# A change to a kernel

A Trainium2 kernel in Tile. Each change is traced through the code before it is run; then its result is given, and at the end why.

## The inputs

From the reference program:

~~~python
D_MODEL = 1024
BATCH = 1
SEQ = 2048
DEPTH = 1
GRID_W = 64
CTX_LEN = 256
D_MIX = D_MODEL
D_CONV = D_MIX // 2
CONV_W = 3
D_MLSTM = D_MIX - D_CONV
N_HEADS = 4
HEAD_DIM = D_MLSTM // N_HEADS
CHUNK = 128
N_EXPERTS = 16
CAPACITY_FACTOR = 2
D_EXPERT = 1408
N_MOD = 6
EPS = 1e-6
D_PROJ = 3 * D_CONV + 4 * D_MLSTM + 4 * N_HEADS
kernel_name = "hybrid_conv_mlstm_ecmoe_dit"
_drawn_inputs = setup_inputs
def setup_inputs(seed: int = 0) -> dict:
    key = jax.random.key(seed)
    ks = jax.random.split(key, 24)
    def nrm(k, shape, s):
        return jax.random.normal(k, shape, jnp.float32) * s
    d = D_MODEL
    gate_b = jnp.stack([nrm(ks[10], (DEPTH, N_HEADS), 0.1),
                        3.0 + 3.0 * jax.random.uniform(ks[11], (DEPTH, N_HEADS), jnp.float32),
                        nrm(ks[12], (DEPTH, N_HEADS), 0.1),
                        3.0 + 3.0 * jax.random.uniform(ks[13], (DEPTH, N_HEADS), jnp.float32)], axis=1)
    return {
        "x": nrm(ks[0], (BATCH, SEQ, d), 1.0),
        "c": nrm(ks[1], (BATCH, d), 1.0),
        "ctx": nrm(ks[2], (BATCH, CTX_LEN, d), 1.0),
        "c_ctx": nrm(ks[3], (d,), 1.0),
        "w_mod": nrm(ks[4], (DEPTH, d, N_MOD * d), 0.5 * d ** -0.5),
        "b_mod": nrm(ks[5], (DEPTH, N_MOD * d), 0.01),
        "g_norm1": 1.0 + nrm(ks[6], (DEPTH, d), 0.02),
        "g_norm2": 1.0 + nrm(ks[7], (DEPTH, d), 0.02),
        "w_in": nrm(ks[8], (DEPTH, d, D_PROJ), d ** -0.5),
        "w_out": nrm(ks[9], (DEPTH, D_MIX, d), D_MIX ** -0.5),
        "conv_w": nrm(ks[14], (DEPTH, CONV_W, D_CONV), CONV_W ** -0.5),
        "conv_b": nrm(ks[15], (DEPTH, D_CONV), 0.01),
        "gate_b": gate_b,
        "g_head": 1.0 + nrm(ks[16], (DEPTH, N_HEADS, HEAD_DIM), 0.02),
        "w_router": nrm(ks[17], (DEPTH, d, N_EXPERTS), d ** -0.5),
        "w_gate_e": nrm(ks[18], (DEPTH, N_EXPERTS, d, D_EXPERT), d ** -0.5),
        "w_up_e": nrm(ks[19], (DEPTH, N_EXPERTS, d, D_EXPERT), d ** -0.5),
        "w_down_e": nrm(ks[20], (DEPTH, N_EXPERTS, D_EXPERT, d), D_EXPERT ** -0.5),
        "g_final": 1.0 + nrm(ks[21], (d,), 0.02),
    }
def setup_inputs(seed=0):
    import zlib
    import numpy as np
    out = dict(_drawn_inputs(seed))
    spreads = {}
    factors = {'ctx': 23.16,
     'c_ctx': 26.624,
     'b_mod': 3.801,
     'g_norm1': 4.785,
     'g_norm2': 8.0,
     'conv_b': 64.0,
     'g_head': 64.0,
     'g_final': 7.401}
    for name, (base, spread) in spreads.items():
        noise = np.random.default_rng([zlib.crc32(name.encode()), seed]).standard_normal(out[name].shape)
        drawn = base * np.exp(spread * noise) if base else spread * noise
        out[name] = __import__('jax').numpy.asarray(drawn.astype(out[name].dtype))
    for name, factor in factors.items():
        out[name] = (out[name] * factor).astype(out[name].dtype)
    return out
~~~

## The kernel

This version passes the check below. Parts that the changes do not touch are left out, as marked.

~~~python
from contextlib import ExitStack
import concourse.bass as bass
import concourse.tile as tile
from concourse import mybir
from concourse._compat import with_exitstack
from concourse.masks import make_identity
F32 = mybir.dt.float32
F32R = mybir.dt.float32r
BF16 = mybir.dt.bfloat16
I32 = mybir.dt.int32
AF = mybir.ActivationFunctionType
ALU = mybir.AluOpType
AX = mybir.AxisListType
PSUM = bass.MemoryType.PSUM
DRAM = bass.MemoryType.DRAM
P = 128
D = 1024
KD = D // P
SEQ = 2048
NCTX = 256
NH = 4
NE = 16
CAP = 2 * SEQ // NE
DF = 1408
NFT = DF // P
EPS = 1e-6
ROW = 64
NCH = SEQ // P
XW = D + NE
NDV = 4
QO, KO, TO, VO, CO, SO, YO, PKW = 0, 512, 1024, 1536, 2052, 2568, 3080, 3592
@with_exitstack
def kernel_body(ctx, tc, x, c, cx, c_ctx, w_mod, b_mod, g_norm1, g_norm2, w_in, w_out, conv_w, conv_b,
                       gate_b, g_head, w_router, w_gate_e, w_up_e, w_down_e, g_final, out):
    nc = tc.nc
    V, S, G, T = nc.vector, nc.scalar, nc.gpsimd, nc.tensor
# ... lines 37 to 42 left out
    con = ctx.enter_context(tc.tile_pool(name="con", bufs=1))
    tiny = ctx.enter_context(tc.tile_pool(name="tiny", bufs=2))
    wrawp = ctx.enter_context(tc.tile_pool(name="wrawp", bufs=2))
    whip = ctx.enter_context(tc.tile_pool(name="whip", bufs=3))
    dram = ctx.enter_context(tc.tile_pool(name="dram", bufs=1, space=DRAM))
    PK = [dram.tile([P, SO], F32, name=f"PK{i}") for i in range(NCH)]
    PG = [dram.tile([P, PKW - SO], F32, name=f"PG{i}") for i in range(NCH)]
    MR = dram.tile([2, NCH, NH * P], F32, name="MR")
    XN = dram.tile([SEQ, XW], F32, name="XN")
    ACC = dram.tile([SEQ, D], F32, name="ACC")
    ident = con.tile([P, P], F32, name="ident")
    make_identity(nc, ident)
    ones = con.tile([P, P], F32, name="ones")
    V.memset(ones, 1.0)
    Tf = con.tile([P, P], F32, name="Tf")
    G.affine_select(out=Tf, in_=ones, pattern=[[1, P]], compare_op=ALU.is_ge, fill=0.0, base=0, channel_multiplier=-1)
    Tb = con.tile([P, P], F32, name="Tb")
    G.affine_select(out=Tb, in_=ones, pattern=[[-1, P]], compare_op=ALU.is_ge, fill=0.0, base=0, channel_multiplier=1)
    nhalf = con.tile([P, 1], F32, name="nhalf")
    V.memset(nhalf, -0.5)
    sg = con.tile([P, 2 * P], F32, name="sg")
    tbs = con.tile([P, 5, 8], F32, name="tbs")
    stp = con.tile([P, 5, 8], F32, name="stp")
    rowc = con.tile([P, 8], F32, name="rowc")
    def rsqrt(dst, src, scale, n):
        w = tiny.tile([P, n], F32, name="rs_w", tag=f"rs_w{n}")
        G.tensor_scalar(w, src, scale, EPS, op0=ALU.mult, op1=ALU.add)
        G.tensor_tensor(dst, w, nhalf.to_broadcast([P, n]), op=ALU.pow)
    def load_w(src, rows, cols):
        raw = wrawp.tile([P, rows, cols], F32, name="wraw", tag="wraw")
        nc.sync.dma_start(raw, src)
        return raw
    def split_w(raw, rows, cols, after=None):
        hi = whip.tile([P, rows, cols], F32R, name="whi", tag="whi")
        if after is not None:
            S.activation(hi[:, 0, 0:1], after, AF.Copy)
        S.activation(hi, raw, AF.Copy)
        lo = whip.tile([P, rows, cols], F32R, name="wlo", tag="wlo")
        V.tensor_sub(lo, raw, hi.bitcast(F32))
        return hi, lo
    vcol = con.tile([P, 96], F32, name="vcol")
    lc = con.tile([P, KD, 2], F32, name="lc")
    A1 = con.tile([P, KD, 2], F32, name="A1")
    B1 = con.tile([P, KD, 2], F32, name="B1")
    A2 = con.tile([P, KD], F32, name="A2")
    B2 = con.tile([P, KD], F32, name="B2")
    e1B = con.tile([P, NCH, NH], F32, name="e1B")
    wtB = con.tile([P, NCH, NH], F32, name="wtB")
    wra = con.tile([P, KD, NE], F32, name="wra")
    lgc = con.tile([P, NE], F32, name="lgc")
    ml2b = con.tile([P, D], F32, name="ml2b")
    ml5b = con.tile([P, D], F32, name="ml5b")
    def mod_row_bcast(psp, wk, row, q, evac):
        raw = load_w(w_mod[:, row * D + q * 256:row * D + (q + 1) * 256].rearrange("(k p) n -> p k n", p=P), KD, 256)
        acc = wk.tile([P, 256], F32, name="macc", bufs=2)
        V.tensor_scalar(acc, raw[:, 0, :], lc[:, 0, 0:1], None, op0=ALU.mult)
        for k in range(1, KD):
            V.scalar_tensor_tensor(acc, raw[:, k, :], lc[:, k, 0:1], acc, op0=ALU.mult, op1=ALU.add)
        evac(acc)
    UA = con.tile([P, 2, NCH, NH], F32, name="UA")
    BA = con.tile([P, 2, NCH, NH], F32, name="BA")
    WI = con.tile([P, 2, NCH, NH], F32, name="WI")
    FL = con.tile([P, 2, NCH, NH], F32, name="FL")
    UMB = con.tile([P, NCH, NH], F32, name="UMB")
    BLB = con.tile([P, NCH, NH], F32, name="BLB")
    CMB = con.tile([16, 4, P], F32, name="CMB")
    MB = con.tile([P, NCH + 1, NH], F32, name="MB")
    Cb0 = con.tile([P, NH, P + 1], F32, name="Cb0")
    gbb = con.tile([P, 16], F32, name="gbb")
    nc.gpsimd.dma_start(gbb, gate_b.rearrange("o a b -> o (a b)").broadcast_to([P, 16]))
    ghb = con.tile([P, 512], F32, name="ghb")
    nc.gpsimd.dma_start(ghb, g_head.rearrange("o a b -> o (a b)").broadcast_to([P, 512]))
    left, right = ExitStack(), ExitStack()
    def pool(st, name, bufs, **kw):
        return st.enter_context(tc.tile_pool(name=name, bufs=bufs, reuse_waits="tile", **kw))
    if True:
# ... lines 119 to 124 left out
        def prep_x(src, nt, xts=None):
            ssq = tiny.tile([P, 4], F32, name="ssq")
            rst = tiny.tile([P, 4], F32, name="rst")
            if xts is None:
                xts = []
                for t in range(nt):
                    xt = wk.tile([P, D], F32, name="xt", bufs=4)
                    nc.sync.dma_start(xt, src[t * P:(t + 1) * P, :])
                    xts.append(xt)
            for t, xt in enumerate(xts):
                xq = wk.tile([P, D], BF16, name="xq", bufs=1)
# ... lines 136 to 139 left out
        def prep_k(xn, k, s, h, st):
# ... lines 141 to 143 left out
            pt = ptr.tile([P, 512], F32, name="pt", tag="tr")
            for t in range(nt):
                T.transpose(pt[:, t * P:(t + 1) * P], xn[t][:, k * P:(k + 1) * P], ident)
            if ntok == 512 or k % 2 == 0:
                st[0] = hp.tile([P, 512], F32R, name="hhi", tag="hhi")
                st[1] = hp.tile([P, 512], F32R, name="hlo", tag="hlo")
# ... lines 150 to 153 left out
            hf = wl.tile([P, 512], F32, name="hf", bufs=2)
# ... lines 155 to 159 left out
        def prep(src, ntok, s):
            h, st = ([], []), [None, None]
            xn = prep_x(src, ntok // P)
            for k in range(KD):
                prep_k(xn, k, s, h, st)
            return h
        wms = []
        for q in range(4):
            for r in range(2):
                if q == 0:
                    m = (wk.tile([P, KD, 256], F32, name="wm", tag="KT", bufs=1) if r else
                         wrawp.tile([P, KD, 256], F32, name="wm", tag="wraw"))
                else:
                    m = whip.tile([P, KD, 256], F32, name="wm", tag="wlo" if r else "whi")
                wms.append(m)
        vrow = wk.tile([72, P], F32, name="vrow", tag="wkk", bufs=1)
# ... lines 176 to 179 left out
        vrow2 = wk.tile([24, P], F32, name="vrow2", tag="Cst1", bufs=1)
# ... lines 181 to 184 left out
        def wm_load(q):
            for r in range(2):
                o_ = r * D + q * 256
                nc.sync.dma_start(wms[q * 2 + r], w_mod[:, o_:o_ + 256].rearrange("(k p) n -> p k n", p=P))
# ... lines 189 to 194 left out
        for t in range(4):
            xt = wk.tile([P, D], F32, name="xt", bufs=4)
# ... lines 197 to 201 left out
        lcr = wk.tile([16, P], F32, name="lcr", tag="Kt", bufs=2)
        S.activation(lcr, vrow[0:16, :], AF.Silu)
        pv = psm.tile([P, 512], F32, name="pv", tag="sm")
        T.transpose(pv[:, 0:16], lcr, ident[:16, :16])
        V.tensor_copy(lc.rearrange("p k s -> p s k"), pv[:, 0:16].rearrange("p (s k) -> p s k", s=2))
        pv = psm.tile([P, 512], F32, name="pv", tag="sm")
# ... lines 208 to 213 left out
        for q in range(4):
            pmf = psm.tile([P, 512], F32, name="pm", tag="sm")
            pm = pmf[:, 0:8].rearrange("p (r i s) -> p r i s", r=2, i=2)
            for r in range(2):
                pr = pmm.tile([P, 512], F32, name="pr", tag="mm")
                for k in range(KD):
                    T.matmul(pr[:2, :256], lc[:, k, :], wms[q * 2 + r][:, k, :], start=k == 0, stop=k == KD - 1)
                mrow = wk.tile([2, 256], F32, name="mrow", tag="cm" if r else "ur", bufs=1)
# ... lines 222 to 239 left out
        wg = wl.tile([P, KD, 16], F32, name="wg", bufs=1)
        nc.gpsimd.dma_start(wg, w_in[:, 3584:3600].rearrange("(k p) n -> p k n", p=P))
        wgp = wl.tile([P, 2, KD, 32], F32R, name="wgp", bufs=1)
        zr = wl.tile([P, KD, 16], F32, name="zr", bufs=1)
# ... lines 244 to 248 left out
        sel = wl.tile([32, 16], F32, name="sel", bufs=1)
        V.tensor_add(sel, ident[:32, 0:16], ident[:32, 16:32])
        mstate = {}
        def gates(h, nch, blk):
# ... lines 253 to 255 left out
            pg = pmm.tile([P, 512], F32, name="pg", tag="mm")
# ... lines 257 to 259 left out
            gsb = wl.tile([32, 512], F32, name="gsb", tag="hf", bufs=2)
            V.tensor_copy(gsb[:, :ntok], pg[:32, :ntok])
            p2 = psm.tile([P, 512], F32, name="p2", tag="sm")
            for t in range(nch):
                T.matmul(p2[:, t * 16:(t + 1) * 16], gsb[:, t * P:(t + 1) * P], sel, start=True, stop=True)
            Gs = wk.tile([P, 4, 16], F32, name="Gs", bufs=1)
# ... lines 266 to 268 left out
            fv = wk.tile([P, 2, 4, NH], F32, name="fv", bufs=1)
            lf = wk.tile([P, 2, 4, NH], F32, name="lf", bufs=1)
            e = wk.tile([P, 2, 4, NH], F32, name="ge", bufs=1)
# ... lines 272 to 279 left out
            pb = psm.tile([P, 512], F32, name="pb", tag="sm")
# ... lines 281 to 284 left out
            bL = wk.tile([P, 2, 4, NH], F32, name="bL", bufs=1)
            V.tensor_copy(bL[:, :, :nch], pb[:, 2 * nn:4 * nn].rearrange("p (d c h) -> p d c h", d=2, h=NH))
            if blk is None:
                bt = wk.tile([P, 2, 2, NH], F32, name="bt", bufs=1)
                ut = wk.tile([P, 2, 2, NH], F32, name="ut", bufs=1)
# ... lines 290 to 296 left out
            uc = wk.tile([P, 2, 4, NH], F32, name="uc", bufs=1)
            V.tensor_copy(uc[:, :, :nch], ut)
            pu = psm.tile([P, 512], F32, name="pu", tag="sm")
            for d in range(2):
                T.transpose(pu[:nn, d * P:(d + 1) * P], uc[:, d, :nch].rearrange("p c h -> p (c h)"), ident)
            ur = wk.tile([16, 2, P], F32, name="ur", bufs=1)
            V.tensor_copy(ur[:nn], pu[:nn, 0:2 * P].rearrange("p (d t) -> p d t", d=2))
            cm = wk.tile([16, 2, P], F32, name="cm", bufs=1)
            V.tensor_tensor_scan(cm[:nn, 0], ur[:nn, 0], ur[:nn, 0], -3e38, op0=ALU.max, op1=ALU.max)
            V.tensor_tensor_scan(cm[:nn, 1, ::-1], ur[:nn, 1, ::-1], ur[:nn, 1, ::-1], -3e38, op0=ALU.max, op1=ALU.max)
            dg = wk.tile([16, 2, 16], F32, name="dg", bufs=1)
            V.tensor_scalar(dg[:nn, 0, :nn], ident[:nn, :nn], cm[:nn, 0, P - 1:P], None, op0=ALU.mult)
            V.tensor_scalar(dg[:nn, 1, :nn], ident[:nn, :nn], cm[:nn, 1, 0:1], None, op0=ALU.mult)
            pum = psm.tile([P, 512], F32, name="pum", tag="sm")
            for d in range(2):
                T.matmul(pum[:, d * nn:(d + 1) * nn], ones[:nn, :], dg[:nn, d, :nn], start=True, stop=True)
            um = wk.tile([P, 2, 4, NH], F32, name="um", bufs=1)
            V.tensor_copy(um[:, :, :nch], pum[:, :2 * nn].rearrange("p (d c h) -> p d c h", d=2, h=NH))
            res = {}
            def chain(d, mprev, umx, bl):
                Mn = wk.tile([P, 4, NH], F32, name="Mn", bufs=1)
                V.tensor_max(Mn[:, :nch], mprev, umx)
                e1 = wk.tile([P, 4, NH], F32, name=f"e1{d}", bufs=2)
                V.tensor_sub(e1[:, :nch], mprev, Mn[:, :nch])
                S.activation(e1[:, :nch], e1[:, :nch], AF.Exp)
                wt = wk.tile([P, 4, NH], F32, name=f"wt{d}", bufs=2)
                V.tensor_sub(wt[:, :nch], uc[:, d, :nch], Mn[:, :nch])
                S.activation(wt[:, :nch], wt[:, :nch], AF.Exp)
                res[d] = (e1, wt)
            mF = wk.tile([P, 5, NH], F32, name="mF", bufs=2)
# ... lines 327 to 335 left out
            if blk is None:
                mBc = wk.tile([P, 3, NH], F32, name="mBc", bufs=1)
# ... lines 338 to 341 left out
                chain(1, mBc[:, 1:3], um[:, 1, :nch], bL)
                V.tensor_copy(MB[:, NCH], mBc[:, 0])
            else:
                V.tensor_copy(UMB[:, blk * 4:blk * 4 + 4], um[:, 1])
                V.tensor_copy(CMB[:, blk], cm[:, 1])
                mrows(0, blk, mF[:, 0:4], cm[:, 0], wk, psm)
            return res
        def mrows(d, blk, mprev, cmx, wk, psm):
            mp = wk.tile([P, 16], F32, name="mp", bufs=1)
            V.tensor_copy(mp.rearrange("p (c h) -> p c h", h=NH), mprev)
            jk = wk.tile([16, 16], F32, name="jk", bufs=1)
            col = wk.tile([16, 1], F32, name="mcol", bufs=1)
            V.scalar_tensor_tensor(jk, mp[:16], 1.0, ident[:16, :16], op0=ALU.mult, op1=ALU.mult, accum_out=col)
            rm = wk.tile([16, P], F32, name="rm", bufs=2)
            V.tensor_scalar(rm, cmx, col, None, op0=ALU.max)
            nc.scalar.dma_start(MR[d, blk * 4:blk * 4 + 4].rearrange("c (h t) -> (c h) t", h=NH), rm)
            pM = psm.tile([P, 512], F32, name="pM", tag="sm")
            T.transpose(pM[:, :16], rm, ident[:16, :16])
            wi = WI[:, d, blk * 4:blk * 4 + 4].rearrange("p c h -> p (c h)")
            V.tensor_sub(wi, mp, pM[:, :16])
            S.activation(wi, wi, AF.Exp)
            fl = FL[:, d, blk * 4:blk * 4 + 4].rearrange("p c h -> p (c h)")
            V.tensor_tensor(fl, BA[:, d, blk * 4:blk * 4 + 4].rearrange("p c h -> p (c h)"), pM[:, :16], op=ALU.add)
            S.activation(fl, fl, AF.Exp, scale=-1.0)
        def wtile(n0):
            raw = load_w(w_in[:, n0:n0 + 256].rearrange("(k p) n -> p k n", p=P), KD, 256)
            return split_w(raw, KD, 256)
        def wstat(w, i, h, ntok):
            hi, lo = w
            his, los = h
            ps = pmm.tile([P, 512], F32, name="ps", tag="mm")
            for k in range(KD):
                wh = hi[:, k, i * P:(i + 1) * P]
                T.matmul(ps[:, :ntok], wh, his[k], start=k == 0, stop=False)
                T.matmul(ps[:, :ntok], wh, los[k], start=False, stop=False)
                T.matmul(ps[:, :ntok], lo[:, k, i * P:(i + 1) * P], his[k], start=False, stop=k == KD - 1)
            return ps
        def hstat(w, h, t):
            hi, lo = w
            his, los = h
            ps = pmm.tile([P, 512], F32, name="ps", tag="mm")
            for k in range(KD):
                hh = his[k][:, t * P:(t + 1) * P]
                T.matmul(ps[:, :256], hh, hi[:, k, :], start=k == 0, stop=False)
                T.matmul(ps[:, :256], hh, lo[:, k, :], start=False, stop=False)
                T.matmul(ps[:, :256], los[k][:, t * P:(t + 1) * P], hi[:, k, :], start=False, stop=k == KD - 1)
            return ps
        Cst = {}
        def state_update(KT, t, V1, st, d, Kt=None, first=False):
            e1, wt = st
            wkk = wk.tile([P, NH, P], F32, name="wkk", bufs=1)
            V.tensor_tensor(wkk, Kt, wt[:, t].unsqueeze(2).to_broadcast([P, NH, P]), op=ALU.mult)
            if d == 1 and first is False:
                Cn = Cb0
            else:
                Cn = wk.tile([P, NH, P + 1], F32, name=f"Cst{d}", bufs=2 if d == 0 else 1)
            for hp_ in range(2):
                pu = psm.tile([P, 512], F32, name="pU", tag="sm")
                for i in range(2):
                    hh = hp_ * 2 + i
                    T.matmul(pu[:, i * 129:(i + 1) * 129], wkk[:, hh, :], V1[:, hh, :], start=True, stop=True)
                if first:
                    V.tensor_copy(Cn[:, hp_ * 2:hp_ * 2 + 2], pu[:, :258].rearrange("p (h v) -> p h v", h=2))
                else:
                    for i in range(2):
                        hh = hp_ * 2 + i
                        V.scalar_tensor_tensor(Cn[:, hh], Cst[d][:, hh], e1[:, t, hh:hh + 1],
                                               pu[:, i * 129:(i + 1) * 129], op0=ALU.mult, op1=ALU.add)
            Cst[d] = Cn
        def ktok(KT, t):
            pk = ptr.tile([P, 512], F32, name="pk", tag="tr")
            for hh in range(NH):
                T.transpose(pk[:, hh * P:(hh + 1) * P], KT[:, hh, t * P:(t + 1) * P], ident)
            Kt = wk.tile([P, NH, P], F32, name="Kt", bufs=2)
            S.activation(Kt, pk.rearrange("p (h k) -> p h k", h=NH), AF.Copy)
            return Kt
        KTc = wk.tile([P, NH, NCTX], F32, name="KTc", bufs=4, tag="xt")
        V1cc = wk.tile([P, 2, NH, P + 1], F32, name="V1c", bufs=4, tag="xt")
        V1c = [V1cc[:, 0], V1cc[:, 1]]
        for t in range(2):
            V.memset(V1c[t][:, :, P:P + 1], 1.0)
        pl2 = {}
        cbs = [Cb0]
        def loads(ch):
            pk = pl2["w"].tile([P, SO], F32, name="pk", bufs=2)
            nc.sync.dma_start(pk, PK[ch])
            mb = pl2["w"].tile([P, 2, NH, P], F32, name="mb", bufs=2)
            for d in range(2):
                nc.sync.dma_start(mb[:, d].rearrange("p h t -> p (h t)"), MR[d, ch:ch + 1].broadcast_to([P, 512]))
            return pk, mb
        def stage_a(ch, pk, mb):
            Cb = cbs[0]
            qT = pk[:, QO:QO + 512].rearrange("p (h t) -> p h t", h=NH)
            kT = pk[:, KO:KO + 512].rearrange("p (h t) -> p h t", h=NH)
            Kt = pk[:, TO:TO + 512].rearrange("p (h t) -> p h t", h=NH)
            V1 = pk[:, VO:VO + 516].rearrange("p (h t) -> p h t", h=NH)
            Cf = pk[:, CO:CO + 516].rearrange("p (h t) -> p h t", h=NH)
            G.affine_select(out=mb[:, 0], in_=mb[:, 0], pattern=[[0, NH], [1, P]], compare_op=ALU.is_ge, fill=3e38,
                            base=0, channel_multiplier=-1)
            G.affine_select(out=mb[:, 1], in_=mb[:, 1], pattern=[[0, NH], [-1, P]], compare_op=ALU.is_ge, fill=3e38,
                            base=0, channel_multiplier=1)
            for d in range(2):
                for hh in range(NH):
                    S.activation(mb[:, d, hh], mb[:, d, hh], AF.Exp, scale=-1.0, bias=UA[:, d, ch, hh:hh + 1])
            pP = pl2["sm"].tile([P, NH, P], F32, name="pP", tag="sm")
            for hh in range(NH):
                T.matmul(pP[:, hh], kT[:, hh], qT[:, hh], start=True, stop=True)
            for d in range(2):
                V.tensor_tensor(mb[:, d], pP, mb[:, d], op=ALU.mult)
            yield
            num = pl2["w"].tile([P, 2, NH, P + 1], F32, name="num", bufs=2)
            Cd = (Cf, Cb)
            for d in range(2):
                for hp_ in range(2):
                    pa = pl2["ab"].tile([P, 2, P + 1], F32, name="pa", tag="ab")
                    for i in range(2):
                        hh = hp_ * 2 + i
                        T.matmul(pa[:, i], qT[:, hh], Cd[d][:, hh], start=True, stop=True)
                    pb = pl2["ab"].tile([P, 2, P + 1], F32, name="pb", tag="ab")
                    for i in range(2):
                        hh = hp_ * 2 + i
                        T.matmul(pb[:, i], mb[:, d, hh], V1[:, hh], start=True, stop=True)
                        S.activation(num[:, d, hh], pa[:, i], AF.Copy, scale=WI[:, d, ch, hh:hh + 1])
                    V.tensor_tensor(num[:, d, hp_ * 2:hp_ * 2 + 2], num[:, d, hp_ * 2:hp_ * 2 + 2], pb, op=ALU.add)
            den = pl2["w"].tile([P, 2, NH], F32, name="den", bufs=2)
            V.scalar_tensor_tensor(den, num[:, :, :, P], -1.0, num[:, :, :, P], op0=ALU.mult, op1=ALU.max)
            V.tensor_tensor(den, den, FL[:, :, ch], op=ALU.max)
            V.reciprocal(den, den)
            hm = pl2["w"].tile([P, NH, P], F32, name="hm", bufs=2)
            for hh in range(NH):
                V.tensor_scalar(hm[:, hh], num[:, 0, hh, 0:P], den[:, 0, hh:hh + 1], None, op0=ALU.mult)
                V.scalar_tensor_tensor(hm[:, hh], num[:, 1, hh, 0:P], den[:, 1, hh:hh + 1], hm[:, hh],
                                       op0=ALU.mult, op1=ALU.add)
            hs = pl2["w"].tile([P, NH], F32, name="hs", bufs=2)
            for hh in range(NH):
                S.activation(num[:, 0, hh, 0:P], hm[:, hh], AF.Square, accum_out=hs[:, hh:hh + 1])
            hr = pl2["w"].tile([P, NH], F32, name="hr", bufs=2)
            rsqrt(hr, hs, 1.0 / P, NH)
            yield
            if ch > 0:
                wkk = pl2["w"].tile([P, NH, P], F32, name="wkk", bufs=1)
                V.tensor_tensor(wkk, Kt, wtB[:, ch].unsqueeze(2).to_broadcast([P, NH, P]), op=ALU.mult)
                Cn = pl2["w"].tile([P, NH, P + 1], F32, name="Cn", bufs=2)
                for hp_ in range(2):
                    pu = pl2["ab"].tile([P, 2, P + 1], F32, name="pu", tag="ab")
                    for i in range(2):
                        hh = hp_ * 2 + i
                        T.matmul(pu[:, i], wkk[:, hh], V1[:, hh], start=True, stop=True)
                    for i in range(2):
                        hh = hp_ * 2 + i
                        V.scalar_tensor_tensor(Cn[:, hh], Cb[:, hh], e1B[:, ch, hh:hh + 1], pu[:, i],
                                               op0=ALU.mult, op1=ALU.add)
                cbs[0] = Cn
            yield hm, hr, pk
        for blk in range(4):
            KT = wk.tile([P, NH, 512], F32, name="KT", bufs=1)
            for j in range(2):
                w = wtile(2048 + j * 256)
                if blk == 0:
                    for i in range(2):
                        ps = wstat(w, i, hc, NCTX)
                        S.activation(KTc[:, j * 2 + i, :], ps[:, :NCTX], AF.Copy)
                for i in range(2):
                    ps = wstat(w, i, h, 512)
                    S.activation(KT[:, j * 2 + i, :], ps, AF.Copy)
            if blk == 0:
                pv = psm.tile([P, 512], F32, name="pv", tag="sm")
                T.transpose(pv[:, :24], vrow2, ident[:24, :24])
                V.tensor_copy(vcol[:, 72:96], pv[:, :24])
            V1s = [wk.tile([P, NH, P + 1], F32, name="V1", bufs=4) for _ in range(4)]
            for j in range(2):
                w = wtile(2560 + j * 256)
                if blk == 0:
                    for t in range(2):
                        ps = hstat(w, hc, t)
                        V.tensor_copy(V1c[t][:, j * 2:j * 2 + 2, 0:P], ps[:, :256].rearrange("p (h v) -> p h v", h=2))
                for t in range(4):
                    if j == 0:
                        V.memset(V1s[t][:, :, P:P + 1], 1.0)
                    ps = hstat(w, h, t)
                    V.tensor_copy(V1s[t][:, j * 2:j * 2 + 2, 0:P], ps[:, :256].rearrange("p (h v) -> p h v", h=2))
            if blk == 0:
                gc = gates(hc, 2, None)
            gl = gates(h, 4, blk)
            if blk == 0:
                for d in range(2):
                    for n, t in enumerate((0, 1) if d == 0 else (1, 0)):
                        state_update(KTc, t, V1c[t], gc[d], d, Kt=ktok(KTc, t), first=n == 0)
            for j in range(2):
                w = wtile(1536 + j * 256)
                for i in range(2):
                    ps = wstat(w, i, h, 512)
                    qt = wl.tile([P, 512], F32, name="qt", tag="hf", bufs=2)
                    S.activation(qt, ps, AF.Copy, scale=P ** -0.5)
                    for t in range(4):
                        o_ = QO + (j * 2 + i) * P
                        nc.scalar.dma_start(PK[blk * 4 + t][:, o_:o_ + P], qt[:, t * P:(t + 1) * P])
            for t in range(4):
                ch = blk * 4 + t
                st = nc.scalar
                st.dma_start(PK[ch][:, CO:CO + 516], Cst[0].rearrange("p h v -> p (h v)"))
                Kt = ktok(KT, t)
                if ch < NCH - 1:
                    state_update(KT, t, V1s[t], gl[0], 0, Kt=Kt)
                st.dma_start(PK[ch][:, TO:TO + 512], Kt.rearrange("p h k -> p (h k)"))
                st.dma_start(PK[ch][:, VO:VO + 516], V1s[t].rearrange("p h k -> p (h k)"))
                st.dma_start(PK[ch][:, KO:KO + 512].rearrange("p (h t) -> p h t", h=NH), KT[:, :, t * P:(t + 1) * P])
            if blk == 3:
                V.scalar_tensor_tensor(A2, A2, 1.0, vcol[:, 72:80], op0=ALU.add, op1=ALU.mult)
                for hh in range(NH):
                    V.tensor_tensor_scan(MB[:, NCH - 1::-1, hh], UMB[:, ::-1, hh], BLB[:, ::-1, hh], MB[:, NCH, hh:hh + 1],
                                         op0=ALU.max, op1=ALU.add)
                MnB = wk.tile([P, NCH, NH], F32, name="MnB", bufs=1)
# ... lines 555 to 561 left out
                wr = wk.tile([P, KD, NE], F32, name="wr", bufs=1)
                nc.sync.dma_start(wr, w_router[0].rearrange("(k p) e -> p k e", p=P))
                V.tensor_tensor(wra, wr, A2.unsqueeze(2).to_broadcast([P, KD, NE]), op=ALU.mult)
                b2r = wk.tile([P, KD, P], F32, name="b2r", tag="xt", bufs=4)
                V.tensor_copy(b2r, B2.unsqueeze(2).to_broadcast([P, KD, P]))
                pcr = psm.tile([P, 512], F32, name="pcr", tag="sm")
# ... lines 568 to 573 left out
                pl2["sm"] = pool(right, "p2sm", 1, space=PSUM, side="right")
                ahead = [list(stage_a(NCH - 1, *loads(NCH - 1)))[-1]]
            hnext = prep(x[(blk + 1) * 512:(blk + 2) * 512], 512, 0) if blk < 3 else None
            row = blk + 2
            def mod_tile(q, row=row):
                def ev_b(acc, dst=(ml2b if row == 2 else ml5b), q=q):
                    pq = pmm.tile([P, 512], F32, name="pq", tag="mm")
                    bq = wl.tile([1, 256], F32, name="bq", bufs=2)
                    nc.gpsimd.dma_start(bq, b_mod[0:1, row * D + q * 256:row * D + (q + 1) * 256])
                    T.matmul(pq[:, :256], ones, acc, start=True, stop=False)
                    T.matmul(pq[:, :256], ones[0:1, :], bq, start=False, stop=True)
                    S.activation(dst[:, q * 256:(q + 1) * 256], pq[:, :256], AF.Copy)
                def ev_c(acc, dst=(B2 if row == 3 else A2), q=q, v0=(40 if row == 3 else 48)):
                    pq = pmm.tile([P, 512], F32, name="pq", tag="mm")
                    for i in range(2):
                        T.matmul(pq[:, i:i + 1], acc[:, i * P:(i + 1) * P], ones[:, 0:1], start=True, stop=True)
                    V.tensor_tensor(dst[:, q * 2:q * 2 + 2], vcol[:, v0 + q * 2:v0 + q * 2 + 2], pq[:, 0:2], op=ALU.add)
                mod_row_bcast(psm, wl, row, q, ev_b if row in (2, 5) else ev_c)
            for j in range(2):
                mod_tile(j)
                w = wtile(3072 + j * 256)
                for t in range(4):
                    so = wl.tile([P, 256], F32, name="so", bufs=2)
# ... lines 597 to 601 left out
            for j in range(2):
# ... lines 603 to 605 left out
                for i in range(2):
                    ps = wstat(w, i, h, 512)
                    cst = wl.tile([P, 512], F32, name="cs", bufs=2)
# ... lines 609 to 612 left out
                for i in range(2):
# ... lines 614 to 616 left out
                    y = wl.tile([P, 512], F32, name="y", bufs=2)
# ... lines 618 to 636 left out
    if True:
# ... lines 638 to 640 left out
        def loads_b(ch):
            pg = wk.tile([P, PKW - SO], F32, name="pg", bufs=2)
            nc.sync.dma_start(pg, PG[ch])
            xt = wk.tile([P, D], F32, name="xt", bufs=2)
            nc.sync.dma_start(xt, x[ch * P:(ch + 1) * P, :])
            return pg, xt
        def stage_b(ch, hm, hr, pk, pg, xt):
            so = pg[:, :512]
            yc = pg[:, 512:].rearrange("p (h t) -> p h t", h=NH)
            for hh in range(NH):
                V.scalar_tensor_tensor(hm[:, hh], hm[:, hh], hr[:, hh:hh + 1], so[:, hh * P:(hh + 1) * P],
                                       op0=ALU.mult, op1=ALU.mult)
            yh = wk.tile([P, KD, P], F32R, name="yh", bufs=2)
            yl = wk.tile([P, KD, P], F32R, name="yl", bufs=2)
            S.activation(yh[:, 0:4], yc, AF.Copy)
            V.tensor_sub(yl[:, 0:4], yc, yh.bitcast(F32)[:, 0:4])
            pt = ptr.tile([P, NH, P], F32, name="pt", tag="tr")
            for hh in range(NH):
                T.transpose(pt[:, hh], hm[:, hh], ident)
            S.activation(yh[:, 4:8], pt, AF.Copy)
            V.tensor_sub(yl[:, 4:8], pt, yh.bitcast(F32)[:, 4:8])
            x2 = wk.tile([P, D], F32, name="x2", bufs=2)
            for half in range(2):
                po = pop.tile([P, 512], F32, name="po", tag="po")
                if half:
                    yield x2
                wsl = slice(half * 512, (half + 1) * 512)
                for n_, k in enumerate((4, 5, 6, 7, 0, 1, 2, 3)):
                    if half and n_ == 4:
                        yield x2
                    T.matmul(po, yh[:, k], woh[k][:, wsl], start=n_ == 0, stop=False)
                    T.matmul(po, yh[:, k], wol[k][:, wsl], start=False, stop=False)
                    T.matmul(po, yl[:, k], woh[k][:, wsl], start=False, stop=n_ == KD - 1)
                V.tensor_tensor(x2[:, wsl], po, xt[:, wsl], op=ALU.add)
            nc.scalar.dma_start(ACC[ch * P:(ch + 1) * P, :], x2)
            xs = wk.tile([P, XW], F32, name="xs", bufs=3)
            ss = wk.tile([P, 1], F32, name="ss", bufs=2)
            S.activation(xs[:, :D], x2, AF.Square, accum_out=ss)
            sr = wk.tile([P, 1], F32, name="sr", bufs=2)
            rsqrt(sr, ss, 1.0 / D, 1)
            V.tensor_scalar(xs[:, :D], x2, sr, None, op0=ALU.mult)
            yield xs, x2, sr
        def c_half(xT, x2, half):
            pt = ptr.tile([P, NH, P], F32, name="pt", tag="tr")
            for i in range(4):
                k = half * 4 + i
                T.transpose(pt[:, i], x2[:, k * P:(k + 1) * P], ident)
            if half:
                V.tensor_copy(xT[:, 4:8], pt)
            else:
                S.activation(xT[:, 0:4], pt, AF.Copy)
        def stage_c(ch, xs, sr, xT, tail=None):
            pl = ptr.tile([P, 512], F32, name="pl", tag="tr")
            for half in range(2):
                if half and tail is not None:
                    tail()
                for k in range(half * 4, half * 4 + 4):
                    T.matmul(pl[:, :NE], xT[:, k], wra[:, k], start=k == 0, stop=k == KD - 1)
            lg = wk.tile([P, NE], F32, name="lg", bufs=2)
            V.scalar_tensor_tensor(lg, pl[:, :NE], sr, lgc, op0=ALU.mult, op1=ALU.add)
            nm = wk.tile([P, 1], F32, name="nm", bufs=2)
            V.tensor_reduce(nm, lg, axis=AX.X, op=ALU.max, negate=True)
            sm = wk.tile([P, 1], F32, name="sm", bufs=2)
            S.activation(lg, lg, AF.Exp, bias=nm, accum_out=sm)
            V.reciprocal(sm, sm)
            V.tensor_scalar(xs[:, D:XW], lg, sm, None, op0=ALU.mult)
            nc.scalar.dma_start(XN[ch * P:(ch + 1) * P, :], xs)
            return xs
        def stage_d(ch, xs):
            pt = ptr.tile([P, NH, P], F32, name="pt", tag="tr")
            T.transpose(pt[:NE, 0], xs[:, D:XW], ident)
            if ch < 2:
                V.tensor_copy(sg[:NE, ch * P:(ch + 1) * P], pt[:NE, 0])
                return
            at = wk.tile([NE, P], F32, name="at", bufs=2)
            V.tensor_copy(at, pt[:NE, 0])
            nc.scalar.dma_start(sg[(ch // 2) * NE:(ch // 2 + 1) * NE, (ch % 2) * P:(ch % 2 + 1) * P], at)
        tbi = wk.tile([P, 8], I32, name="tbi", bufs=1)
        G.iota(tbi, pattern=[[1, 8]], base=0, channel_multiplier=0)
        q8 = wk.tile([P, 8], F32, name="q8", bufs=1)
        V.tensor_copy(q8, tbi)
        for i in range(5):
            V.tensor_scalar(tbs[:, i], q8, float(8 ** (4 - i)), None, op0=ALU.mult)
            V.memset(stp[:, i], float(8 ** (4 - i)))
        V.memset(rowc[:, 0:NDV + 1], float(SEQ - CAP))
        V.memset(rowc[:, NDV + 1:8], float(SEQ - 2 * CAP))
        bl, slt = Tf, Tb
        dfi = wk.tile([P, P], I32, name="dfi", bufs=1)
        G.iota(dfi, pattern=[[1, P]], base=P, channel_multiplier=-1)
        V.tensor_scalar(dfi, dfi, NE - 1, None, op0=ALU.bitwise_and)
        V.tensor_scalar(bl, dfi, 0.0, None, op0=ALU.is_equal)
        G.affine_select(out=slt, in_=bl, pattern=[[1, P]], compare_op=ALU.is_gt, fill=0.0, base=0, channel_multiplier=-1)
        woh, wol = {}, {}
        for n_, k2 in enumerate((2, 3, 0, 1)):
            raw = load_w(w_out[k2 * 2 * P:(k2 + 1) * 2 * P, :].rearrange("(k p) n -> p k n", p=P), 2, D)
            if n_ < 3:
                hi = whip.tile([P, 2, D], F32R, name="whi", tag="whi")
                lo = whip.tile([P, 2, D], F32R, name="wlo", tag="wlo")
            else:
                hi = wk.tile([P, 2, D], F32R, name="whi3", bufs=1)
                lo = wk.tile([P, 2, D], F32R, name="wlo3", bufs=1)
            V.tensor_mul(raw, raw, ml2b.unsqueeze(1).to_broadcast([P, 2, D]))
            S.activation(hi, raw, AF.Copy)
            V.tensor_sub(lo, raw, hi.bitcast(F32))
            woh[2 * k2], woh[2 * k2 + 1] = hi[:, 0], hi[:, 1]
            wol[2 * k2], wol[2 * k2 + 1] = lo[:, 0], lo[:, 1]
        ra, rb = ahead[0], None
        def new_xT():
            return wk.tile([P, KD, P], F32, name="xT", bufs=1)
        rc = None
        for ch in range(NCH - 2, -1, -1):
            ga = stage_a(ch, *loads(ch))
            next(ga)
            if rc is not None:
                stage_d(ch + 3, rc)
            if rb is not None:
                xT = new_xT()
                c_half(xT, rb[1], 0)
                c_half(xT, rb[1], 1)
            gb = stage_b(ch + 1, *ra, *loads_b(ch + 1))
            next(gb)
            next(ga)
            next(gb)
            nb = next(gb)
            if rb is not None:
                rc = stage_c(ch + 2, rb[0], rb[2], xT)
            ra, rb = next(ga), nb
        gb = stage_b(0, *ra, *loads_b(0))
        next(gb)
        stage_d(2, rc)
        xT = new_xT()
        c_half(xT, rb[1], 0)
        c_half(xT, rb[1], 1)
        x2 = next(gb)
        rc = stage_c(1, rb[0], rb[2], xT)
        xT = new_xT()
        c_half(xT, x2, 0)
        nb = next(gb)
        stage_d(1, rc)
        rc = stage_c(0, nb[0], nb[2], xT, tail=lambda: c_half(xT, x2, 1))
        stage_d(0, rc)
    left.close()
    right.close()
    lst = ctx.enter_context(tc.tile_pool(name="lst", bufs=1, reuse_waits="tile"))
    AH = lst.tile([P, 2, 8, NE], BF16, name="AHi")
    RB = lst.tile([P, NE, 16, 4], BF16, name="RB")
    i128 = lst.tile([P, P], BF16, name="i128")
    with tc.tile_pool(name="rt", bufs=1, reuse_waits="tile") as rt, tc.tile_pool(name="rtp", bufs=2, space=PSUM, reuse_waits="tile") as rtp:
        i128i = rt.tile([P, P], I32, name="i128i")
        G.iota(i128i, pattern=[[1, P]], base=1, channel_multiplier=0)
        G.tensor_copy(i128, i128i)
        jci = rt.tile([P, 2, 8, 2], I32, name="jci")
        G.iota(jci[:, :, :, 0], pattern=[[1, 2], [2, 8]], base=0, channel_multiplier=0)
        G.iota(jci[:, :, :, 1], pattern=[[0, 2], [0, 8]], base=0, channel_multiplier=1)
        jpc = rt.tile([P, 2, 8, 2], BF16, name="jpc")
        G.tensor_copy(jpc, jci)
        cnt = rt.tile([P, 8], F32, name="cnt")
        V.memset(cnt, 0.0)
        jks = [rt.tile([P, 2 * P], BF16, name=f"jk{q}") for q in range(1, 8)]
        js = rt.tile([P, 8], F32, name="js")
        nj = rt.tile([P, 1], F32, name="nj")
        def select(key, first):
            cand = rt.tile([P, 8], F32, name="cand", bufs=3)
            V.tensor_scalar(cand, tbs[:, 0], first - 0.5, None, op0=ALU.add)
            for i in range(5):
                for q in range(1, NDV + 1):
                    V.tensor_scalar(jks[q - 1], key, cand[:, q:q + 1], 0.0, op0=ALU.is_lt, op1=ALU.add,
                                    accum_out=cnt[:, q:q + 1])
                for q in range(NDV + 1, 8):
                    S.activation(jks[q - 1], key, AF.Sign, scale=-1.0, bias=cand[:, q:q + 1], accum_out=cnt[:, q:q + 1])
                ct = rt.tile([P, 8], F32, name="ctb", bufs=2)
                if i < 4:
                    G.tensor_scalar(ct, tbs[:, i + 1], cand[:, 0:1], None, op0=ALU.add)
                else:
                    G.tensor_scalar(ct, cand[:, 0:1].to_broadcast([P, 8]), 0.5, None, op0=ALU.add)
                pn = rtp.tile([P, 512], F32, name="pn", tag="pn")
                T.matmul(pn[:, :8], bl, cnt, start=True, stop=True)
                V.scalar_tensor_tensor(js[:, 1:8], pn[:, 1:8], 1.0, rowc[:, 1:8], op0=ALU.mult, op1=ALU.is_le, accum_out=nj)
                cand = rt.tile([P, 8], F32, name="cand", bufs=3)
                V.scalar_tensor_tensor(cand, stp[:, i], nj, ct, op0=ALU.mult, op1=ALU.add)
            return cand[:, 0:1]
        sgi = sg.bitcast(I32)
        ki = rt.tile([P, 2 * P], I32, name="ki")
        top = rt.tile([P, 2 * P], F32, name="top")
        V.tensor_scalar(ki, sgi, 15, None, op0=ALU.logical_shift_right)
        V.tensor_copy(top, ki)
        kj = rt.tile([P, 2 * P], I32, name="kj")
        V.tensor_scalar(kj, sgi, 32767, None, op0=ALU.bitwise_and)
        low = rt.tile([P, 2 * P], F32, name="low")
        G.tensor_scalar(low, kj, 1.0, None, op0=ALU.add)
        tt = select(top, 0.0)
        key = rt.tile([P, 2 * P], F32, name="key")
        V.tensor_scalar(key, top, tt, 65536.0, op0=ALU.is_gt, op1=ALU.mult)
        V.scalar_tensor_tensor(top, top, tt, low, op0=ALU.is_equal, op1=ALU.mult)
        V.tensor_add(key, key, top)
        kt = select(key, 1.0)
        gt = rt.tile([P, 2 * P], BF16, name="gt")
        V.tensor_scalar(gt, key, kt, None, op0=ALU.is_gt)
        eq = rt.tile([P, 2 * P], BF16, name="eq")
        V.tensor_scalar(eq, key, kt, None, op0=ALU.is_equal)
        sc = rt.tile([P, 2, 2 * P], F32, name="sc")
        zz = rt.tile([P, 2 * P], BF16, name="zz")
        V.memset(zz, 0.0)
        V.tensor_tensor_scan(sc[:, 0], gt, zz, 0.0, op0=ALU.add, op1=ALU.add)
        V.tensor_tensor_scan(sc[:, 1], eq, zz, 0.0, op0=ALU.add, op1=ALU.add)
        pn = rtp.tile([P, 512], F32, name="pn", tag="pn")
        T.matmul(pn[:, 0:1], bl, sc[:, 0, 2 * P - 1:2 * P], start=True, stop=True)
        T.matmul(pn[:, 1:3], slt, sc[:, :, 2 * P - 1], start=True, stop=True)
        off = rt.tile([P, 4], F32, name="off")
        V.tensor_copy(off[:, 0:3], pn[:, 0:3])
        lim = rt.tile([P, 1], F32, name="lim")
        V.tensor_add(lim, off[:, 0:1], off[:, 2:3])
        V.tensor_scalar(lim, lim, -1.0, float(CAP), op0=ALU.mult, op1=ALU.add)
        G.tensor_add(off[:, 3:4], off[:, 1:2], off[:, 2:3])
        V.scalar_tensor_tensor(eq, sc[:, 1], lim, eq, op0=ALU.is_le, op1=ALU.mult)
        V.tensor_add(gt, gt, eq)
# ... lines 857 to 859 left out
        pn = rtp.tile([P, 512], F32, name="pn", tag="pn")
        for i in range(2):
            T.transpose(pn[:, i * P:(i + 1) * P], sc[:, 0, i * P:(i + 1) * P], ident)
        hib = rt.tile([P, 2, 8, NE], BF16, name="hib")
# ... lines 864 to 873 left out
    with tc.tile_pool(name="xw", bufs=2, reuse_waits="tile") as xraw, tc.tile_pool(name="xh", bufs=2, reuse_waits="tile") as xhi, \
            tc.tile_pool(name="ex", bufs=2, reuse_waits="tile") as wk, \
            tc.tile_pool(name="exmm", bufs=3, space=PSUM, reuse_waits="tile") as pmm, \
            tc.tile_pool(name="extr", bufs=1, space=PSUM, reuse_waits="tile") as ptr, \
            tc.tile_pool(name="exac", bufs=4, space=PSUM, reuse_waits="tile") as pac:
        def xprep(e):
            oh = wk.tile([P, 2, 8, P], BF16, name="oh", bufs=1)
# ... lines 881 to 884 left out
            pi = ptr.tile([P, 512], F32, name="pi", tag="tr")
# ... lines 886 to 888 left out
            ic = wk.tile([P, 4], F32, name="ic", bufs=1)
            V.tensor_copy(ic, pi[:, 0:4])
            idx = wk.tile([P, 2], I32, name="idx", bufs=3)
            icv = ic.rearrange("p (h f) -> p f h", f=2)
            V.scalar_tensor_tensor(idx[:, ::-1], icv[:, 0], float(P), icv[:, 1], op0=ALU.mult, op1=ALU.add)
            gxs = [wk.tile([P, XW], F32, name="gx", bufs=2) for _ in range(2)]
# ... lines 895 to 897 left out
            gg = wk.tile([P, 2], F32, name="gg", bufs=2)
            for hf_ in range(2):
                V.tensor_copy(gg[:, hf_:hf_ + 1], gxs[hf_][:, D + e:D + e + 1])
            xh = wk.tile([P, KD, 2 * P], F32R, name="xh", bufs=2)
            xl = wk.tile([P, KD, 2 * P], F32R, name="xl", bufs=2)
            for k2 in range(KD // 2):
                pt = ptr.tile([P, 2, 2 * P], F32, name="ptx", tag="tr")
# ... lines 905 to 908 left out
                for i in range(2):
                    k = k2 * 2 + i
                    S.activation(xh[:, k], pt[:, i], AF.Identity, scale=A2[:, k:k + 1], bias=B2[:, k:k + 1])
                    xf = wk.tile([P, 2 * P], F32, name="xf", bufs=2)
# ... lines 913 to 915 left out
        def wsplit_d(src, rows, gate=None, after=None):
            raw = xraw.tile([P, rows, D], F32, name="draw", tag="draw")
            if gate is not None:
                V.tensor_copy(raw[:, 0, 0:1], gate)
            nc.sync.dma_start(raw, src)
            hi = xhi.tile([P, rows, D], F32R, name="dhi", tag="dhi")
            if after is not None:
                S.activation(hi[:, 0, 0:1], after, AF.Copy)
            S.activation(hi, raw, AF.Copy)
            lo = xhi.tile([P, rows, D], F32R, name="dlo", tag="dlo")
            V.tensor_sub(lo, raw, hi.bitcast(F32))
            return hi, lo
# ... lines 928 to 930 left out
        def rms(a, q):
            fs = wk.tile([P, 1], F32, name="fs", bufs=2)
            S.activation(q, a, AF.Square, accum_out=fs)
            fr = wk.tile([P, 1], F32, name="fr", bufs=2)
            rsqrt(fr, fs, 1.0 / D, 1)
            return fr
        def early(t):
            a = wk.tile([P, D], F32, name="ea", tag="yv" if t % 2 else "ea", bufs=2 if t % 2 else 1)
            nc.sync.dma_start(a, ACC[t * P:(t + 1) * P, :])
            q = wk.tile([P, D], BF16, name="eq", tag="oh", bufs=1)
            fr = rms(a, q)
            V.scalar_tensor_tensor(a, a, fr, gfb, op0=ALU.mult, op1=ALU.mult)
            nc.sync.dma_start(out[t * P:(t + 1) * P, :], a)
# ... lines 944 to 957 left out
        def rows(e, hf_):
            return bass.IndirectOffsetOnAxis(ap=idx_of[e][:, hf_:hf_ + 1], axis=0)
        idx_of = {}
        def finish(e, xp, accs, hfs=(0, 1)):
            gg = xp[2]
            idx_of[e] = xp[3]
            for hf_ in hfs:
                yv = wk.tile([P, D], F32, name="yv", bufs=2)
                if e >= NE - 2:
                    ar = wk.tile([P, XW], F32, name="gx", bufs=2)[:, :D]
# ... lines 968 to 979 left out
                q = wk.tile([P, D], BF16, name="eq", tag="oh", bufs=1)
# ... lines 981 to 986 left out
        for e in range(NE):
# ... lines 988 to 990 left out
            for pr in range(npair):
# ... lines 992 to 1001 left out
                for i in range(n):
                    ps = pmm.tile([P, 2, 2 * P], F32, name="psx", tag="mm")
# ... lines 1004 to 1010 left out
                    sgt = wk.tile([P, 2 * P], F32, name="sgt", bufs=2)
                    S.activation(sgt, ps[:, 0], AF.Silu)
                    V.tensor_tensor(sgt, ps[:, 1], sgt, op=ALU.mult)
                    hh = wk.tile([P, 2 * P], F32R, name="hh", bufs=4)
                    S.activation(hh, sgt, AF.Copy)
                    hl = wk.tile([P, 2 * P], F32R, name="hl", bufs=4)
# ... lines 1017 to 1019 left out
                if pend and not (e == NE - 1 and last):
                    pe, pxp, paccs, ppr, plast = pend.pop()
                    if paccs is None:
                        paccs = [pac.tile([P, 512], F32, name="ac", tag="ac") for _ in range(4)]
# ... lines 1024 to 1043 left out
_INS = ["x", "c", "ctx", "c_ctx", "w_mod", "b_mod", "g_norm1", "g_norm2", "w_in", "w_out", "conv_w", "conv_b",
        "gate_b", "g_head", "w_router", "w_gate_e", "w_up_e", "w_down_e", "g_final"]
_OUTS = [((1, SEQ, D), "float32")]
def kernel(**inputs):
# ... lines 1048 to 1052 left out
    for name in _INS:
        a = _np.ascontiguousarray(inputs[name])
        arrays[f"in_{name}_dram"] = a
        args.append(nc.dram_tensor(f"in_{name}_dram", a.shape, mybir.dt.from_np(a.dtype), kind="ExternalInput").ap())
    for i, (shape, dtype) in enumerate(_OUTS):
        dt = mybir.dt.from_np(_np.dtype(dtype))
        args.append(nc.dram_tensor(f"out_{i}_dram", shape, dt, kind="ExternalOutput").ap())
# ... lines 1060 to 1064 left out
~~~

## The check

Each version is built for the chip and then run in the instruction-level simulator with its race detector on. The run must end, and the outputs must be finite and agree with the reference within bounds. A version can fail by a data race, a semaphore race, a deadlock, NaN or inf, wrong values, a read of memory that it has not written, or a refusal by the build. The simulator fills memory that was never written with NaN and refuses most reads of bytes that still belong to an earlier tile. Tile gives a tile its slot at its first write; tiles of one tag take their slots in the order in which the code first writes them, while other ready work may be reordered; a deadlock over slots is found when the kernel is built.

## Change 1, to the kernel above

~~~diff
--- before.py
+++ after.py
@@ -748,9 +748,10 @@
         def new_xT():
             return wk.tile([P, KD, P], F32, name="xT", bufs=1)
         rc = None
+        ga = stage_a(NCH - 2, *loads(NCH - 2))
+        next(ga)
         for ch in range(NCH - 2, -1, -1):
-            ga = stage_a(ch, *loads(ch))
-            next(ga)
+            gn = None
             if rc is not None:
                 stage_d(ch + 3, rc)
             if rb is not None:
@@ -761,10 +762,14 @@
             next(gb)
             next(ga)
             next(gb)
+            if ch > 0:
+                gn = stage_a(ch - 1, *loads(ch - 1))
+                next(gn)
             nb = next(gb)
             if rb is not None:
                 rc = stage_c(ch + 2, rb[0], rb[2], xT)
             ra, rb = next(ga), nb
+            ga = gn
         gb = stage_b(0, *ra, *loads_b(0))
         next(gb)
         stage_d(2, rc)
~~~

### Trace

1. The diff, hunk by hunk.
 - Hunk 1: `ga = stage_a(NCH - 2, *loads(NCH - 2))` and its `next(ga)` move in front of the loop. In the loop, `gn = None` takes their place. Tags touched: `pk`, `mb` (2 slots each), `pP` (pool p2sm, 1 slot).
 - Hunk 2: after the second `next(gb)`, for `ch > 0`, `gn = stage_a(ch - 1, ...)` is made and run to its first yield. This comes before the last `next(ga)` of `ch`.
 - Hunk 2, end: `ga = gn` hands the generator to the next trip. Tags `num`, `den`, `hm`, `hs`, `hr`, `wkk`, `Cn` and pool `ab` are reached by the later segments.

2. Loop indices. First trip ch=14: the generator in `ga` is for 14, and `gn` is for 13. Middle trip ch=7: `ga` is 7, `gn` is 6. Last trip ch=0: `if ch > 0` is false, `gn` stays None, and `ga = None` is never used afterwards. `ra` is then stage 0's result for `stage_b(0, *ra, ...)`. Generators and chunks match.

3. Do `pk` and `mb` fit in two slots? On ch=14, pk14 is still needed by the third segment (`Kt`, `V1` in the `if ch > 0` block) when pk13 is loaded. pk15's last read was in its own third segment, which ran through `list(...)[-1]`; `stage_b` takes `pk` but reads nothing from it. Live: pk14 and pk13, two slots. pk12 needs pk14, whose last reader is stage 14's third segment, written earlier in the code. mb14 is last read by the `pb` matmuls of segment two, before mb13's load. Both close.

4. `pP` has one slot. pP13 is written after pP14's two `V.tensor_tensor(mb[:, d], pP, ...)` reads, all in segment one of 14. Closed. The `ab` tiles are filled and drained within one segment each, and no `ab` tile crosses a yield.

5. What does the moved segment one read from Python state? Its first line is `Cb = cbs[0]`, executed at the first `next`. The third segment ends with `cbs[0] = Cn`. Formerly the first `next` of ch-1 came after the third `next` of ch. Now it comes before. Who holds which state?
 - `ahead`: stage 15 has Cb = Cb0, writes Cn15, sets cbs[0] = Cn15.
 - Before the loop: stage 14 captures Cn15. Correct.
 - Trip 14: stage 13 captures cbs[0] = Cn15, then stage 14's third segment writes Cn14 and sets cbs[0].
 - Trip 13: stage 12 captures Cn14, then stage 13's third segment forms Cn13 from its own Cb, which is Cn15.
 Stage 13 should use Cn14. The backward recurrence skips a link, so values would be wrong if the kernel ran.

6. Does the stale capture also stretch tile lifetimes? `Cn = pl2["w"].tile([P, NH, P + 1], F32, name="Cn", bufs=2)` has two slots. Assigning the slots: Cn15 takes one, Cn14 the other. Cn13's first write is `V.scalar_tensor_tensor(Cn[:, hh], Cb[:, hh], ...)` at hh=0, with Cb = Cn15. At that moment Cn15 still has reads at hh=0, 1, 2 and 3 of that very group, and Cn14 is still to be read by stage 12's `pa` matmuls and its update. Neither slot can be free.

7. Could reordering free one? Cn15 is released only after all its accessors, and one is the instruction that needs the slot. Cn14's release needs stage 12's third segment, whose own first write is Cn12, after Cn13 in the tag's order. The wait is a cycle on every schedule. In the old code Cn13 read Cn14 while Cn15 had no reader left, so two slots sufficed.

8. The lines that set `pl2["w"]` are left out. If Cn15 lived in another pool instance than the loop's, would the cycle go? Cn14 and Cn13 would take the two slots, then Cn12 would be written from Cb = Cn14 with Cn13 awaiting stage 11. The same cycle appears one trip later.

9. Remaining: `hm`, `hr`, `num`, `den` are first written in segments two, whose order between chunks is unchanged. `stage_b`, `c_half` and `stage_c` keep their order among themselves. No new operand kinds are added.

10. Weighing: the stale `Cb = cbs[0]` gives both wrong state values and three live `Cn` tiles on two slots. The slot cycle is certain and is found when the kernel is built, so it precedes any wrong value. Forecast: deadlock over the `Cn` slots.

Verdict before the run: it deadlocks (chance of passing: 2 in 100).

### Result

The version deadlocked.

~~~text
DeadlockException: Deadlock detected!
Tile wraw_10769 (needed by I-10770, InstDMACopy from kernel.py::73) is waiting for a slot of tag 'wraw' (without tag= or offset=, a tile's tag is its name) of pool 'wrawp' (bufs=2); all of that tag's slots are held by wraw_10635, wraw_10642.
Tile Cn_7379 (needed by I-7383, InstTensorScalarPtr from kernel.py::492) is waiting for a slot of tag 'Cn' (without tag= or offset=, a tile's tag is its name) of pool 'p2a' (bufs=2); all of that tag's slots are held by Cn_6207, Cn_7169.
Tile pk_7741 (needed by I-7742, InstDMACopy from kernel.py::427) is waiting for a slot of tag 'pk' (without tag= or offset=, a tile's tag is its name) of pool 'p2a' (bufs=2); all of that tag's slots are held by pk_7311, pk_7526.
Tile wkk_7807 (needed by I-7808, InstTensorTensor from kernel.py::483) is waiting for a slot of tag 'wkk' (without tag= or offset=, a tile's tag is its name) of pool 'p2a' (bufs=1); all of that tag's slots are held by wkk_7592.
Tile mb_7958 (needed by I-7959, InstDMACopy from kernel.py::430) is waiting for a slot of tag 'mb' (without tag= or offset=, a tile's tag is its name) of pool 'p2a' (bufs=2); all of that tag's slots are held by mb_7528, mb_7743.
Tile pu_7600 (needed by I-7601, InstMatmult from kernel.py::489) is waiting for a slot of tag 'ab' of pool 'p2ab' (bufs=3); all of that tag's slots are held by pu_7380, pu_7385, pu_7595.
Tile pg_8268 (needed by I-8269, InstDMACopy from kernel.py::643) is waiting for a slot of tag 'pg' (without tag= or offset=, a tile's tag is its name) of pool 'p2' (bufs=2); all of that tag's slots are held by pg_7838, pg_8053.
Tile xt_8270 (needed by I-8271, InstDMACopy from kernel.py::645) is waiting for a slot of tag 'xt' (without tag= or offset=, a tile's tag is its name) of pool 'p2' (bufs=2); all of that tag's slots are held by xt_7840, xt_8055.
If the tiles on a line above must be live at the same time, raise bufs= for their tag or give some of them another tag.
[cut]
~~~

## Trying a fix

Steps 5 to 7 found this fault: `Cn_7379`, needed by the `V.scalar_tensor_tensor` at line 492, waits while `Cn_6207` and `Cn_7169` hold both slots of tag `Cn` in `p2a`. The early `Cb = cbs[0]` must move behind the first yield.

~~~diff
--- before.py
+++ after.py
@@ -431,5 +431,4 @@
             return pk, mb
         def stage_a(ch, pk, mb):
-            Cb = cbs[0]
             qT = pk[:, QO:QO + 512].rearrange("p (h t) -> p h t", h=NH)
             kT = pk[:, KO:KO + 512].rearrange("p (h t) -> p h t", h=NH)
@@ -451,4 +450,5 @@
             yield
             num = pl2["w"].tile([P, 2, NH, P + 1], F32, name="num", bufs=2)
+            Cb = cbs[0]
             Cd = (Cf, Cb)
             for d in range(2):
~~~

Segment two of ch-1 runs a trip later, after ch's third segment has set `cbs[0] = Cn`, so each stage reads the right state and only two `Cn` tiles live. Segment one never uses `Cb`; stage 15 still gets `Cb0`. For `pk`, `mb`, `pP` and `hm`, every holder of a needed slot has its last reader earlier in the code. No tile or space is added. The remaining risk is a fault in left-out lines that the deadlock hid. Chance of passing: 94 in 100.

The patched version passed the check.

The run confirms that with `Cb = cbs[0]` behind the first yield the build orders every tile and the values agree, in the simulator and not on a chip. The patch cures the fault for the check. It gives up nothing of the change: segment one of ch-1 still precedes the last segment of ch. A third `Cn` slot alone would have left the skipped link of step 5. Both edits were tried together as one move.

## Why change 1 failed

The rule has two parts. As stated under The check, a tile gets its slot at its first write, in the code's order within its tag. A slot is free again only once the last use of the tile that holds it is done. Before the change, `ra, rb = next(ga), nb` ran the third segment of `ch`, with `cbs[0] = Cn`, ahead of the next trip's `stage_a`, so the early capture always took the newest state.

The second fault, of step 5, has its own rule: a generator's body runs only when it is advanced, and a local such as `Cb` keeps the object that `cbs[0]` held at that moment. Late rebinding of `cbs[0]` does not reach it. One move of the line answers both rules.

On a chip. The build stops while the instructions are being ordered, so no program exists and nothing reaches a chip.

The trace in hindsight. The forecast was right. Steps 5 to 7 decided it, and they hold. Step 8 allowed for the left-out lines that set `pl2["w"]`; the message settles that doubt, since tag `Cn` waits in pool `p2a` with both slots held by other `Cn` tiles. The second fault of step 5, stage 13 updating from Cn15 instead of Cn14, never ran, because the build stopped.

To carry over. When a generator's first segment is moved ahead of another generator's last one, check every shared Python variable it captures before its first yield, and recount against `bufs` the live tiles of that variable's tag and of every tag that the moved segment writes.
